# A change to a kernel

A Trainium2 kernel in Tile. Each change is traced through the code before it is run; then its result is given, and at the end why.

## The inputs

From the reference program:

~~~python
D_MODEL = 1024
BATCH = 1
SEQ = 512
DEPTH = 2
N_HEADS = 16
HEAD_DIM = D_MODEL // N_HEADS
HD = N_HEADS * HEAD_DIM
D_FF = ((8 * D_MODEL + 3 * 256 - 1) // (3 * 256)) * 256
PLE_DIM = 256
BLOCK_Q = 128
N_A = DEPTH // 2
N_B = DEPTH - N_A
EPS = 1e-6
kernel_name = 'yoco_stickbreak_fox_hybrid'
_drawn_inputs = setup_inputs
def setup_inputs(seed: int = 0) -> dict:
    key = jax.random.key(seed)
    ks = jax.random.split(key, 20)
    f32 = jnp.float32
    def w(k, shape, fan_in, extra=1.0):
        return jax.random.normal(k, shape, f32) * (fan_in ** -0.5) * extra
    def gain(k, shape):
        return 1.0 + 0.05 * jax.random.normal(k, shape, f32)
    res_scale = (2.0 * DEPTH) ** -0.5
    return {
        'x': jax.random.normal(ks[0], (BATCH, SEQ, D_MODEL), f32),
        'p': jax.random.normal(ks[1], (DEPTH, BATCH, SEQ, PLE_DIM), f32),
        'attn_norm_g': gain(ks[2], (DEPTH, D_MODEL)),
        'sb_w_qkv': w(ks[3], (N_A, D_MODEL, 3 * HD), D_MODEL),
        'sb_w_o': w(ks[4], (N_A, HD, D_MODEL), HD, res_scale),
        'shared_norm_g': gain(ks[5], (D_MODEL,)),
        'shared_w_kvf': w(ks[6], (D_MODEL, 2 * HD + N_HEADS), D_MODEL),
        'shared_b_f': 0.1 * jax.random.normal(ks[7], (N_HEADS,), f32),
        'shared_k_norm_g': gain(ks[8], (HEAD_DIM,)),
        'fox_w_q': w(ks[9], (N_B, D_MODEL, HD), D_MODEL),
        'fox_q_norm_g': gain(ks[10], (N_B, HEAD_DIM)),
        'fox_w_o': w(ks[11], (N_B, HD, D_MODEL), HD, res_scale),
        'ffn_norm_g': gain(ks[12], (DEPTH, D_MODEL)),
        'ffn_w_gu': w(ks[13], (DEPTH, D_MODEL, 2 * D_FF), D_MODEL),
        'ffn_w_d': w(ks[14], (DEPTH, D_FF, D_MODEL), D_FF, res_scale),
        'ple_norm_g': gain(ks[15], (DEPTH, D_MODEL)),
        'ple_w_gate': w(ks[16], (DEPTH, D_MODEL, D_MODEL), D_MODEL),
        'ple_w_proj': w(ks[17], (DEPTH, PLE_DIM, D_MODEL), PLE_DIM, res_scale),
    }
def setup_inputs(seed=0):
    import zlib
    import numpy as np
    out = dict(_drawn_inputs(seed))
    spreads = {}
    factors = {'attn_norm_g': 2.671,
     'shared_norm_g': 3.205,
     'shared_b_f': 5.806,
     'shared_k_norm_g': 8.0,
     'fox_q_norm_g': 6.839,
     'ple_norm_g': 8.0}
    for name, (base, spread) in spreads.items():
        noise = np.random.default_rng([zlib.crc32(name.encode()), seed]).standard_normal(out[name].shape)
        drawn = base * np.exp(spread * noise) if base else spread * noise
        out[name] = __import__('jax').numpy.asarray(drawn.astype(out[name].dtype))
    for name, factor in factors.items():
        out[name] = (out[name] * factor).astype(out[name].dtype)
    return out
~~~

## The kernel

This version passes the check below.

~~~python
from contextlib import ExitStack, nullcontext
import numpy as np
import concourse.bass as bass
import concourse.tile as tile
from concourse import mybir
from concourse.masks import make_identity
from concourse._compat import with_exitstack
F32 = mybir.dt.float32
F32R = mybir.dt.float32r
AF = mybir.ActivationFunctionType
ALU = mybir.AluOpType
PSUM = bass.MemoryType.PSUM
P = 128
S = 512
ND = 8
NF = 22
NH = 16
NP = 8
EPS = 1e-6
EXPLN = "natural_log_exp_and_others"
HALVES = [(0, 256), (256, 256)]
FULL = [(0, 512)]
G_ATTN = (0, 32)
G_FFN = (8, 40)
G_PLE = (16, 48)
G_SHARED = 24
C_KG, C_QG, C_BF = 56, 57, 58
NG = 60
WO_SPLIT = 4
I32 = mybir.dt.int32
BF16 = mybir.dt.bfloat16
def run(steps):
    while True:
        try:
            next(steps)
        except StopIteration as e:
            return e.value
class Filler:
    def __init__(self):
        self.queue = []
    def add(self, name, steps):
        self.queue.append((name, steps))
    def pump(self, n):
        while n > 0 and self.queue:
            try:
                next(self.queue[0][1])
                n -= 1
            except StopIteration:
                self.queue.pop(0)
                n -= 1
    def finish(self, name):
        while any(q[0] == name for q in self.queue):
            self.pump(1)
    def drain(self):
        while self.queue:
            self.pump(1)
@with_exitstack
def trunk(ctx, tc, xT, pT, small, wf, wall, out, dump=None):
    nc = tc.nc
    dump = dump or {}
    const = ctx.enter_context(tc.tile_pool(name="const", bufs=1))
    res = ctx.enter_context(tc.tile_pool(name="res", bufs=1))
    wpool = ctx.enter_context(tc.tile_pool(name="wpool", bufs=3))
    tp = ctx.enter_context(tc.tile_pool(name="tp", bufs=4))
    ppool = {}
    dpool = ctx.enter_context(tc.tile_pool(name="dpool", bufs=1, space=bass.MemoryType.DRAM))
    sm = const.tile([P, NG], F32, name="sm")
    h = []
    for k in range(ND):
        h.append(res.tile([P, S], F32, name=f"h{k}", tag=f"h{k}"))
    nc.sync.dma_start(h[0], xT[:, :S])
    raw0 = wpool.tile([P, 1024], F32, name="raw0", tag="raw", bufs=2)
    nc.sync.dma_start(raw0[:, :512], wall[0, :, :512])
    nc.sync.dma_start(sm, small)
    nc.sync.dma_start(raw0[:, 512:], wall[0, :, 512:])
    ident = const.tile([P, P], F32, name="ident")
    make_identity(nc, ident)
    identb = const.tile([P, P], BF16, name="identb")
    nc.vector.tensor_copy(identb, ident)
    masks = []
    for i, (op, fill) in enumerate(((ALU.is_gt, -1.0e30), (ALU.is_ge, 1.0e30))):
        mf = tp.tile([P, S], F32, name="mf", tag="ta")
        nc.gpsimd.memset(mf[:, :P], 0.0)
        nc.gpsimd.affine_select(out=mf[:, :P], in_=mf[:, :P], pattern=[[1, P]], compare_op=op,
                                fill=fill, base=0, channel_multiplier=-1)
        mb = const.tile([P, P], BF16, name=f"mask{i}")
        nc.vector.tensor_copy(mb, mf[:, :P])
        masks.append(mb)
    one = const.tile([P, 1], F32, name="one")
    nc.vector.memset(one, 1.0)
    gq8 = const.tile([P, 1], F32, name="gq8")
    nc.vector.tensor_scalar_mul(gq8, sm[:, C_QG:C_QG + 1], -0.125)
    def table(name):
        tc.keep_in_program_order(nc.scalar.preload_act_table_set(name))
    def minus(out, a, b):
        nc.vector.tensor_tensor(out, a, b.bitcast(F32), ALU.subtract)
    raws, units = {0: raw0}, {}
    gains = {}
    state = {"unit": 0, "block": 0, "low": "vector"}
    NU = wall.shape[0]
    def fetch(u):
        raws[u] = wpool.tile([P, 1024], F32, name=f"raw{u}", tag="raw", bufs=2)
        nc.sync.dma_start(raws[u], wall[u])
    def load_unit(u):
        if u not in raws:
            fetch(u)
        raw = raws.pop(u)
        wh = wpool.tile([P, 1024], F32R, name=f"wh{u}", tag="wh", bufs=WBUFS)
        wl = wpool.tile([P, 1024], F32R, name=f"wl{u}", tag="wl", bufs=WBUFS)
        if u in gains:
            cols = gains[u]
            n = 1024 // len(cols)
            for k, col in enumerate(cols):
                c, g = slice(k * n, (k + 1) * n), sm[:, col:col + 1]
                nc.scalar.activation(wh[:, c], raw[:, c], AF.Copy, scale=g)
                nc.vector.scalar_tensor_tensor(wl[:, c], raw[:, c], g, wh[:, c].bitcast(F32),
                                               ALU.mult, ALU.subtract)
        elif u == 0:
            for c in (slice(0, 512), slice(512, 1024)):
                nc.scalar.copy(wh[:, c], raw[:, c])
                minus(wl[:, c], raw[:, c], wh[:, c])
        else:
            nc.scalar.copy(wh, raw)
            if state["low"] == "dma":
                nc.scalar.activation(wl, raw, AF.Copy, scale=-1.0)
                nc.gpsimd.dma_start(wl, wall[u], accum_op=ALU.add)
            else:
                minus(wl, raw, wh)
        units[u] = (wh, wl)
    def block(b, nb=1, last=None):
        u = b // 8
        while state["unit"] <= min(u + AHEAD if last is None else last, NU - 1):
            load_unit(state["unit"])
            state["unit"] += 1
        wh, wl = units[u]
        c = (b % 8) * P
        return wh[:, c:c + nb * P], wl[:, c:c + nb * P]
    def take(n):
        b = state["block"]
        state["block"] = b + n
        return b
    bh = [res.tile([P, ND, S], F32R, name=f"bh{i}", tag=f"bh{i}") for i in range(2)]
    bl = [res.tile([P, ND, S], F32R, name=f"bl{i}", tag=f"bl{i}") for i in range(2)]
    acc = res.tile([P, S], F32, name="acc")
    def emit_x(k, buf, gcol, square=True, c0=0, cn=S):
        c = slice(c0, c0 + cn)
        xh, xl, x = bh[buf][:, k, c], bl[buf][:, k, c], h[k][:, c]
        if gcol is None:
            nc.scalar.copy(xh, x)
            minus(xl, x, xh)
        else:
            g = sm[:, gcol + k:gcol + k + 1]
            nc.scalar.activation(xh, x, AF.Copy, scale=g)
            nc.vector.scalar_tensor_tensor(xl, x, g, xh.bitcast(F32), ALU.mult, ALU.subtract)
        if square:
            add_square(k, c0, cn)
    def add_square(k, c0=0, cn=S):
        c = slice(c0, c0 + cn)
        if k == 0:
            nc.scalar.activation(acc[:, c], h[k][:, c], AF.Square)
        else:
            sq = tp.tile([P, S], F32, name="sq", tag="ta")
            nc.scalar.activation(sq[:, :cn], h[k][:, c], AF.Square)
            nc.vector.tensor_tensor(acc[:, c], acc[:, c], sq[:, :cn], ALU.add)
    def newton(m, n, i):
        r = tp.tile([P, n], F32, name="r", tag=f"r{i}")
        u = tp.tile([P, n], F32, name="u", tag=f"u{i}")
        nc.vector.tensor_single_scalar(u.bitcast(I32), m.bitcast(I32), 1, op=ALU.arith_shift_right)
        nc.vector.tensor_scalar(r.bitcast(I32), u.bitcast(I32), -1.0, float(0x5F3759DF),
                                op0=ALU.mult, op1=ALU.add)
        for _ in range(3):
            nc.vector.tensor_tensor(u, r, r, ALU.mult)
            nc.vector.scalar_tensor_tensor(u, u, -0.5, m, ALU.mult, ALU.mult)
            nc.vector.scalar_tensor_tensor(r, u, 1.5, r, ALU.add, ALU.mult)
        return r
    def pin(mm, first):
        if first:
            tc.keep_in_program_order(mm)
    def norm_sums(pool=None, tag="d"):
        ps = (pool or ppool["d"]).tile([P, S], F32, name="ssq", tag=tag)
        for j in range(4):
            pin(nc.tensor.matmul(ps[:, j:j + 1], acc[:, j * P:(j + 1) * P], one, start=True, stop=True),
                j == 0)
        m = tp.tile([P, 4], F32, name="m", tag="m")
        nc.vector.tensor_scalar(m, ps[:, :4], 1.0 / 1024, EPS, op0=ALU.mult, op1=ALU.add)
        return m, newton(m, 4, 4)
    def norm_spread(r, pool, tag):
        pb = pool.tile([P, S], F32, name="pb", tag=tag)
        for j in range(4):
            pin(nc.tensor.matmul(pb[:, j * P:(j + 1) * P], r[:, j:j + 1].to_broadcast([P, P]), ident,
                                 start=True, stop=True), j == 0)
        rb = tp.tile([P, S], F32, name="rb", tag="rb", bufs=1)
        nc.scalar.copy(rb, pb)
        return rb
    def norm_bounce(r):
        row = dpool.tile([4, P], F32, name="row", tag="row", bufs=2)
        nc.sync.dma_start(row.rearrange("j p -> p j"), r)
        rb = tp.tile([P, S], F32, name="rb", tag="rb", bufs=1)
        nc.sync.dma_start(rb, row.rearrange("j p -> (j p)").unsqueeze(0).to_broadcast([P, S]))
        return rb
    def mm3(ps, wblk, xh, xl, first, last):
        wh, wl = wblk
        nc.tensor.matmul(ps, wh, xh, start=first, stop=False)
        nc.tensor.matmul(ps, wh, xl, start=False, stop=False)
        nc.tensor.matmul(ps, wl, xh, start=False, stop=last)
    def dense_steps(b0, xs, c0=0, cn=S):
        ps = ppool["d"].tile([P, S], F32, name="ps", tag="d")
        for i, (xh, xl) in enumerate(xs):
            mm3(ps[:, :cn], block(b0 + i), xh[:, c0:c0 + cn], xl[:, c0:c0 + cn],
                i == 0, i == len(xs) - 1)
            if i < len(xs) - 1:
                yield
        return ps
    def dense(*args):
        return run(dense_steps(*args))
    def operand(buf, ks=range(ND)):
        return [(bh[buf][:, k, :], bl[buf][:, k, :]) for k in ks]
    def grow(n, ps, c0=0, cn=S):
        nc.vector.tensor_tensor(h[n][:, c0:c0 + cn], h[n][:, c0:c0 + cn], ps[:, :cn], ALU.add)
    def ffn(layer, buf, g_next):
        last = layer == 1
        with tc.tile_pool(name=f"pf{layer}", bufs=8, space=PSUM, reuse_waits="tile") as ppool["d"], \
                tc.tile_pool(name=f"ffn{layer}", bufs=1, reuse_waits="tile") as fp, \
                tc.tile_pool(name=f"fft{layer}", bufs=2, reuse_waits="tile") as ft:
            NO = NF - ND
            eh = fp.tile([P, NO, S], F32R, name="eh")
            el = fp.tile([P, NO, S], F32R, name="el")
            acts = operand(1 - buf) + [(eh[:, f, :], el[:, f, :]) for f in range(NO)]
            xs = operand(buf)
            table("silu_and_others")
            rb = None
            waiting = []
            def gated():
                f, g, u = waiting.pop(0)
                s = ft.tile([P, S], F32, name="s", tag="s")
                nc.vector.tensor_tensor(s, g, rb, ALU.mult)
                nc.scalar.activation(s, s, AF.Silu)
                nc.vector.tensor_tensor(s, s, u, ALU.mult)
                nc.vector.tensor_tensor(s, s, rb, ALU.mult)
                ah, al = acts[f]
                nc.scalar.copy(ah, s)
                minus(al, s, ah)
            for f in range(NF):
                g = dense(take(8), xs)
                u = dense(take(8), xs)
                waiting.append((f, g, u))
                if f == 0:
                    m, r = norm_sums()
                elif f == 1:
                    rb = norm_bounce(r)
                    gated()
                    gated()
                else:
                    gated()
            table("sigmoid_and_others")
            pf = ft.tile([P, 2, S], F32, name="pf", tag="pf", bufs=1)
            ph = ft.tile([P, 2, S], F32R, name="ph", tag="ph", bufs=1)
            pl = ft.tile([P, 2, S], F32R, name="pl", tag="pl", bufs=1)
            nc.sync.dma_start(pf, pT[layer].rearrange("p (k s) -> p k s", k=2))
            nc.scalar.copy(ph, pf)
            minus(pl, pf, ph)
            for n in range(ND):
                grow(n, dense(take(NF), acts))
                emit_x(n, buf, G_PLE[layer])
            dumph(f"h_ffn{layer}")
            px = [(ph[:, k, :], pl[:, k, :]) for k in range(2)]
            def open_gate(pg):
                s = ft.tile([P, S], F32, name="s", tag="s")
                nc.vector.tensor_tensor(s, pg, rb, ALU.mult)
                nc.scalar.activation(s, s, AF.Sigmoid)
                return s
            def close_gate(n, s, pp):
                cn = S // len(pp)
                for c0, ps in pp:
                    c = slice(c0, c0 + cn)
                    nc.vector.tensor_tensor(s[:, c], s[:, c], ps[:, :cn], ALU.mult)
                    nc.vector.tensor_tensor(h[n][:, c], h[n][:, c], s[:, c], ALU.add)
                    if last:
                        nc.sync.dma_start(out[:, n * S + c0:n * S + c0 + cn], h[n][:, c])
                    else:
                        emit_x(n, 1 - buf, g_next, True, c0, cn)
            blocks = [take(10) for n in range(ND)]
            def project(n):
                return [(c0, dense(blocks[n], px, c0, cn)) for c0, cn in (HALVES if n == ND - 1 else FULL)]
            def gate(n):
                return dense(blocks[n] + 2, xs)
            pp0 = project(0)
            pg0 = gate(0)
            m, r = norm_sums()
            pg1 = gate(1)
            pp1 = project(1)
            rb = norm_bounce(r)
            close_gate(0, open_gate(pg0), pp0)
            close_gate(1, open_gate(pg1), pp1)
            for n in range(2, ND - 2):
                s = open_gate(gate(n))
                close_gate(n, s, project(n))
            ss = [open_gate(gate(n)) for n in (ND - 2, ND - 1)]
            for n, s in zip((ND - 2, ND - 1), ss):
                close_gate(n, s, project(n))
            dumph(f"h_ple{layer}")
    def dumph(name):
        if name in dump:
            for k in range(ND):
                nc.sync.dma_start(dump[name][:, k * S:(k + 1) * S], h[k])
    def attention(layer, buf):
        stick = layer == 0
        mask = masks[layer]
        xs = operand(buf)
        with tc.tile_pool(name=f"pa{layer}", bufs=1, space=PSUM, reuse_waits="tile") as pa, \
                tc.tile_pool(name=f"pz{layer}", bufs=ZB[layer], space=PSUM, reuse_waits="tile") as pz, \
                tc.tile_pool(name=f"pd{layer}", bufs=3, space=PSUM, reuse_waits="tile") as ppool["d"], \
                tc.tile_pool(name=f"at1{layer}", bufs=1, reuse_waits="tile") as a1, \
                tc.tile_pool(name=f"at2{layer}", bufs=2, reuse_waits="tile") as a2:
            w3h = a1.tile([P, 512], F32R, name="w3h")
            w3l = a1.tile([P, 512], F32R, name="w3l")
            w2h = a1.tile([P, 640], F32R, name="w2h")
            w2l = a1.tile([P, 640], F32R, name="w2l")
            w1h = a1.tile([P, 256], F32R, name="w1h")
            w1l = a1.tile([P, 256], F32R, name="w1l")
            nc.gpsimd.memset(w2h[:, 512:640].bitcast(F32), 0.0)
            nc.gpsimd.memset(w2l[:, 512:640].bitcast(F32), 0.0)
            vq = {}
            tok = {}
            def by_token(emit, banks=(), between=None, passes=((0, 1), (2, 3))):
                b = take(32)
                banks = list(banks)
                for sts in passes:
                    pss = [(banks.pop(0) if banks else bank("d"))() for _ in sts]
                    for k in range(ND):
                        wh, wl = block(b + 4 * k, 4, b // 8 + 3 if sts[-1] < 3 else None)
                        for st, ps in zip(sts, pss):
                            xh, xl = (x[:, st * P:(st + 1) * P] for x in xs[k])
                            nc.tensor.matmul(ps, xh, wh, start=k == 0, stop=False)
                            nc.tensor.matmul(ps, xh, wl, start=False, stop=False)
                            nc.tensor.matmul(ps, xl, wh, start=False, stop=k == ND - 1)
                            if st != sts[-1] or k < ND - 1:
                                yield
                    if sts[-1] < 3 and between is not None:
                        between()
                    for st, ps in zip(sts, pss):
                        emit(st, ps)
                    if sts[-1] < 3:
                        yield
            def values(q, banks=(), **how):
                for a in range(2):
                    if q == 0:
                        t = (bh, bl)[a][1 - buf][:, 4:8, :]
                        vq[a] = t.rearrange("p t (a b d) -> p t a b d", a=4, b=2)
                    else:
                        vq[2 + a] = a2.tile([P, 4, 4, 2, 64], F32R, name="v", tag="v")
                def emit(st, ps):
                    rc = tok["r"][:, st:st + 1]
                    for a in range(2):
                        src = ps[:, a * 256:a * 256 + 256].rearrange("p (a d) -> p a d", a=4)
                        vh, vl = (vq[2 * q + a][:, st, :, i, :] for i in range(2))
                        nc.scalar.activation(vh, src, AF.Copy, scale=rc)
                        nc.vector.scalar_tensor_tensor(vl, src, rc, vh.bitcast(F32),
                                                       ALU.mult, ALU.subtract)
                yield from by_token(emit, banks, **how)
            def bank(tag):
                pool, bufs = {"d": (ppool["d"], 3), "v": (pa, 1), "t": (pa, TB[layer]), "n": (pz, 1),
                              "z": (pz, ZB[layer])}[tag]
                return lambda: pool.tile([P, S], F32, name="pb", tag=tag, bufs=bufs)
            if stick:
                v0 = values(0, (bank("v"), bank("t"), bank("t")), passes=((0, 1, 2, 3),))
                for _ in range(4 * (ND - 1)):
                    next(v0)
                _, r = norm_sums(pz, "z")
                tok["r"] = r
                for sign in (1, -1):
                    tok[sign] = a1.tile([P, 4], F32, name=f"rq{sign + 1}")
                    nc.vector.tensor_scalar_mul(tok[sign], r, sign * 0.125)
                run(v0)
                rb = norm_spread(r, pz, "z")
            oh, ol = bh[1 - buf], bl[1 - buf]
            if not stick:
                wfr = tp.tile([P, S], F32, name="wfr", tag="ta")
                nc.sync.dma_start(wfr[:, :P], wf)
                w3 = wfr[:, :P].rearrange("p (k n) -> p k n", k=8)
                nc.vector.tensor_tensor(
                    w3, w3, sm[:, G_SHARED:G_SHARED + 8].unsqueeze(2).to_broadcast([P, 8, 16]), ALU.mult)
                wfs = tp.tile([P, S], F32R, name="wfs", tag="ta")[:, :384].rearrange("p (k n) -> p k n", k=8)
                nc.gpsimd.memset(wfs.bitcast(F32), 0.0)
                nc.scalar.copy(wfs[:, :, :16], w3)
                minus(wfs[:, :, 32:48], w3, wfs[:, :, :16])
            def forget():
                fps = bank("t")()
                for k in range(ND):
                    last = k == ND - 1
                    if not last:
                        nc.tensor.matmul(fps[:48], wfs[:, k, :], xs[k][0], start=k == 0, stop=False)
                    nc.tensor.matmul(fps[:16], wfs[:, k, :16], xs[k][1], start=False, stop=False)
                    if last:
                        nc.tensor.matmul(fps[:48], wfs[:, k, :], xs[k][0], start=False, stop=True)
                zf = a2.tile([P, S], F32, name="zf", tag="w", bufs=WB[layer])
                nc.scalar.copy(zf[:16], fps[32:48])
                nc.vector.tensor_tensor(zf[:16], zf[:16], fps[:16], ALU.add)
                yield
                nc.vector.tensor_tensor(zf[:16], zf[:16], tok["rb"][:16], ALU.mult)
                nc.vector.tensor_scalar_add(zf[:16], zf[:16], sm[:16, C_BF:C_BF + 1])
                ef = a2.tile([P, S], F32, name="ef", tag="w", bufs=WB[layer])
                nc.scalar.activation(ef[:16], zf[:16], AF.Abs)
                nc.scalar.activation(ef[:16], ef[:16], AF.Exp, scale=-1.0)
                nc.scalar.activation(ef[:16], ef[:16], AF.Ln, bias=1.0)
                nc.vector.scalar_tensor_tensor(zf[:16], zf[:16], 0.0, ef[:16], ALU.min, ALU.subtract)
                gex = a2.tile([P, S], F32, name="gex", tag="w", bufs=WB[layer])[:16]
                nc.vector.tensor_tensor_scan(gex, zf[:16], zf[:16], 0.0, ALU.add, ALU.bypass)
                nc.vector.tensor_tensor(gex, zf[:16], gex, ALU.subtract)
                if "gex" in dump:
                    nc.sync.dma_start(dump["gex"], gex)
                gdram = dpool.tile([16, S], F32, name="gdram")
                nc.gpsimd.dma_start(gdram, gex)
                tok["g"] = gdram
            dd = {}
            def put(p, qs, qsc, ks, ksc):
                qd = [a2.tile([P, S], F32R, name="qd", tag="qd", bufs=4) for _ in range(2)]
                kd = [a2.tile([P, S], F32R, name="kd", tag="kd", bufs=4) for _ in range(2)]
                ke = [a2.tile([P, S], F32R, name="ke", tag="ke", bufs=4) for _ in range(2)]
                mine = [slice(0, 64), slice(64, 128)]
                other = [slice(64, 128), slice(0, 64)]
                def sc(s, i):
                    return s if isinstance(s, float) else s[mine[i]]
                def split(hi, hp, lo, lp, x, scale):
                    for i in range(2):
                        nc.scalar.activation(hi[i][hp[i]], x[mine[i]], AF.Copy, scale=sc(scale, i))
                    for i in range(2):
                        nc.vector.scalar_tensor_tensor(lo[i][lp[i]], x[mine[i]], sc(scale, i),
                                                       hi[i][hp[i]].bitcast(F32), ALU.mult, ALU.subtract)
                def put_q(qs):
                    split(qd, mine, qd, other, qs, qsc)
                def put_k(ks):
                    split(ke, mine, kd, mine, ks, ksc)
                    for i in range(2):
                        for a, b in ((kd, ke), (ke, kd)):
                            nc.gpsimd.dma_start(a[i][other[i]].bitcast(F32), b[i][mine[i]].bitcast(F32))
                k = yield from ks
                put_k(k)
                yield
                q = yield from qs
                put_q(q)
                for i in range(2):
                    dd[2 * p + i] = (qd[i], kd[i], ke[i])
            def qk(p):
                kb, qb = take(8), take(8)
                def keys():
                    ps = yield from dense_steps(kb, xs)
                    t = tp.tile([P, S], F32, name="kr", tag="ta")
                    nc.vector.tensor_tensor(t, ps, rb, ALU.mult)
                    return t
                yield from put(p, dense_steps(qb, xs), 1.0, keys(), 1.0)
            qn = {}
            def group(g, before=None, after=None):
                t = a2.tile([P, 4, 512], F32, name="qn", tag="qn", bufs=1)
                qn[g] = t
                def emit(st, ps):
                    flat = ps.rearrange("p (a d) -> p a d", a=8)
                    sq = tp.tile([P, 8, 64], F32, name="sqn", tag="ta")
                    nc.scalar.activation(sq, flat, AF.Square)
                    mm = tp.tile([P, 8], F32, name="mm", tag="mm")
                    nc.vector.tensor_reduce(mm, sq, mybir.AxisListType.X, ALU.add)
                    nc.vector.tensor_scalar(mm, mm, 1.0 / 64, tok["em"][:, st:st + 1],
                                            op0=ALU.mult, op1=ALU.add)
                    r2 = tp.tile([P, 8], F32, name="r2", tag="r2")
                    u2 = tp.tile([P, 8], F32, name="u2", tag="u2")
                    nc.scalar.activation(r2, mm, AF.Ln)
                    nc.scalar.activation(r2, r2, AF.Exp, scale=-0.5)
                    nc.vector.tensor_tensor(u2, r2, r2, ALU.mult)
                    nc.vector.scalar_tensor_tensor(u2, u2, -0.5, mm, ALU.mult, ALU.mult)
                    nc.vector.scalar_tensor_tensor(r2, u2, 1.5, r2, ALU.add, ALU.mult)
                    nc.vector.tensor_tensor(t[:, st].rearrange("p (a d) -> p a d", a=8), flat,
                                            r2.unsqueeze(2).to_broadcast([P, 8, 64]), ALU.mult)
                if before is None:
                    yield from by_token(emit)
                else:
                    steps = by_token(emit, (bank("d"), bank("d"), bank("n"), bank("d")), before)
                    for _ in range(3 * ND):
                        yield next(steps)
                    after()
                    yield from steps
            def expand(p):
                def turned(what):
                    c = (what == "k") * 256 + (p % 2) * P
                    def f():
                        ps = bank("n")()
                        for st in range(4):
                            nc.tensor.transpose(ps[:, st * P:(st + 1) * P],
                                                qn[p // 2][:, st, c:c + P], ident)
                        return ps
                        yield
                    return f()
                yield from put(p, turned("q"), gq8, turned("k"), sm[:, C_KG:C_KG + 1])
            def scores(zt, c, n, d, j, s0):
                qd, kd, ke = d
                t = slice(j * P, (j + 1) * P)
                nc.tensor.matmul(zt[:, c:c + n], qd[:, t], ke[:, s0:s0 + n], start=True, stop=False)
                nc.tensor.matmul(zt[:, c:c + n], qd[:, t], kd[:, s0:s0 + n], start=False, stop=False)
                cm = c + j * P - s0
                nc.tensor.matmul(zt[:, cm:cm + P], identb, mask, start=False, stop=True)
            TILES = [[(0, 0, 512)], [(1, 0, 384)], [(2, 0, 256), (3, 256, 128)]]
            ww = {}
            def front(hd):
                d = dd.pop(hd)
                ws = {}
                if not stick:
                    gb = a2.tile([P, S], F32, name="gb", tag="gb")
                    nc.gpsimd.dma_start(gb, gdram[hd:hd + 1, :].to_broadcast([P, S]))
                for ti, segs in enumerate(TILES):
                    n = sum(sg[2] for sg in segs)
                    z = pz.tile([P, S], F32, name="z", tag="z")
                    if ti == 2:
                        scores(z, 128, 256, d, 3, 256)
                    scores(z, 0, segs[0][2], d, segs[0][0], segs[0][0] * P)
                    z = z[:, :n]
                    w = a2.tile([P, S], F32, name="w", tag="w", bufs=WB[layer])
                    if stick:
                        e = tp.tile([P, S], F32, name="e", tag="ta")
                        for out, sign in ((e, -1), (w, 1)):
                            for j, c, m in segs:
                                nc.scalar.activation(out[:, c:c + m], z[:, c:c + m], AF.Sigmoid,
                                                     scale=tok[sign][:, j:j + 1])
                        for j, c, m in segs:
                            nc.vector.tensor_tensor_scan(e[:, c:c + m], e[:, c:c + m], e[:, c:c + m], 1.0,
                                                         ALU.mult, ALU.bypass)
                            nc.vector.tensor_tensor(w[:, c + 1:c + m], w[:, c + 1:c + m],
                                                    e[:, c:c + m - 1], ALU.mult)
                    else:
                        mx = a2.tile([P, 4], F32, name="mx", tag="mx", bufs=4)
                        ns = len(segs)
                        for si, (j, c, m) in enumerate(segs):
                            nc.vector.tensor_tensor_reduce(
                                w[:, c:c + m], z[:, c:c + m], gb[:, j * P:], 1.0, 3.0e38,
                                ALU.add, ALU.min, mx[:, si:si + 1])
                        for si, (j, c, m) in enumerate(segs):
                            nc.scalar.activation(w[:, c:c + m], w[:, c:c + m], AF.Exp, scale=-1.0,
                                                 bias=mx[:, si:si + 1], accum_out=mx[:, 2 + si:3 + si])
                        nc.vector.reciprocal(mx[:, 2:2 + ns], mx[:, 2:2 + ns])
                        for si, (j, c, m) in enumerate(segs):
                            nc.scalar.activation(w[:, c:c + m], w[:, c:c + m], AF.Copy,
                                                 scale=mx[:, 2 + si:3 + si])
                    for j, c, m in segs:
                        ws[j] = (w, c)
                    if ti < 2:
                        yield
                ww[hd] = ws
            at = {}
            def back(hd):
                ws = ww.pop(hd)
                p, i = hd // 2, hd % 2
                if i == 0:
                    at[p] = a2.tile([P, S], F32, name="at", tag="at", bufs=1)
                po = pa.tile([P, S], F32, name="po", tag="v")
                v = vq[hd // 4]
                def blk(j, s):
                    w, c = ws[j]
                    return w[:, c + (s - j) * P:c + (s - j + 1) * P]
                groups = [
                    ([(j, 3) for j in range(4)], w3h, w3l, [(3, 0, 512)]),
                    ([(j, 2) for j in range(3)] + [(0, 0)], w2h, w2l, [(2, 0, 384), (0, 384, 256)]),
                    ([(0, 1), (1, 1)], w1h, w1l, [(1, 0, 256)]),
                ]
                def turn(gi):
                    blks, th, tl, uses = groups[gi]
                    n = len(blks) * P
                    pt = pa.tile([P, S], F32, name="pt", tag="t", bufs=TB[layer])
                    for bi, (j, s) in enumerate(blks):
                        nc.tensor.transpose(pt[:, bi * P:(bi + 1) * P], blk(j, s), ident)
                    nc.scalar.copy(th[:, :n], pt[:, :n])
                    minus(tl[:, :n], pt[:, :n], th[:, :n])
                def product(gi, low):
                    blks, th, tl, uses = groups[gi]
                    for s, c, m in uses:
                        vv = v[:, s, hd % 4].rearrange("p a d -> p (a d)")
                        nc.tensor.matmul(po[:, :m], vv, (tl if low else th)[:, c:c + m],
                                         start=gi == 0 and not low, stop=gi == 2 and low)
                turn(0)
                yield
                turn(1)
                yield
                product(0, False)
                yield
                turn(2)
                yield
                product(1, False)
                product(0, True)
                yield
                product(2, False)
                product(1, True)
                product(2, True)
                mine = slice(64 * i, 64 * i + 64)
                other = slice(64 - 64 * i, 128 - 64 * i)
                a = at[p]
                nc.scalar.copy(a[mine], po[other])
                if p == NP - 1:
                    nc.vector.tensor_tensor(oh[mine, p, :], a[mine], po[mine], ALU.add)
                nc.vector.tensor_tensor(a[mine], a[mine], po[mine], ALU.add)
                if p == NP - 1:
                    minus(ol[mine, p, :], a[mine], oh[mine, p, :])
                elif i == 1:
                    nc.scalar.copy(oh[:, p, :], a)
                    minus(ol[:, p, :], a, oh[:, p, :])
            state["low"] = LOW[layer]
            fill = Filler()
            if stick:
                run(qk(0))
            else:
                def sums():
                    m, tok["r"] = norm_sums(pz, "z")
                    tok["em"] = a1.tile([P, 4], F32, name="em")
                    nc.vector.tensor_scalar_mul(tok["em"], m, EPS)
                    next(gates)
                def spread():
                    tok["rb"] = norm_spread(tok["r"], pz, "z")
                    run(gates)
                gates = forget()
                run(group(0, sums, spread))
                gdram = tok["g"]
                run(expand(0))
            for e in attn_order(layer)[2:]:
                i = int(e[1:])
                if e == "e7":
                    continue
                fill.add(e, qk(i) if e[0] == "p" else expand(i) if e[0] == "e" else
                         group(i) if e[0] == "g" else values(i, (bank("v"),) if i == 0 else ()))
            def first_part():
                for n in range(ND):
                    ps = yield from dense_steps(take(WO_SPLIT), operand(1 - buf, range(WO_SPLIT)))
                    grow(n, ps)
                    yield
            for hd in range(LEAD[layer]):
                run(front(hd))
                if hd + 1 < LEAD[layer]:
                    fill.finish(f"p{LEAD[layer] // 2}")
            with (tc.manual_schedule(engines={mybir.EngineType.PE}) if PIN[layer] else nullcontext()):
                for hd in range(NH):
                    if hd == 2 * WO_SPLIT:
                        fill.add("wo", first_part())
                    if not stick and hd == NH - 5:
                        at_ = [i for i, q in enumerate(fill.queue) if q[0] == "e6"]
                        fill.queue.insert(at_[0] + 1 if at_ else 0, ("e7", expand(7)))
                    nxt = hd + LEAD[layer]
                    if nxt < NH:
                        fill.finish(f"{'p' if stick else 'e'}{nxt // 2}")
                        f = front(nxt)
                    else:
                        f = iter(())
                    if hd % 8 == 0:
                        fill.finish(f"v{hd // 8}")
                    g = back(hd)
                    less = LESS[layer] if hd >= NH // 2 else 0
                    for what, n in STEPS[layer]:
                        next(f if what == "f" else g, None)
                        fill.pump(n - (less > 0 and n > 1))
                        less -= n > 1
                    run(g)
            fill.drain()
            state["low"] = "vector"
            if "o" in dump:
                nc.sync.dma_start(dump["o"].rearrange("p (k s) -> p k s", k=8), oh.bitcast(F32))
            late = operand(1 - buf, range(WO_SPLIT, NP))
            bs = [take(len(late)) for n in range(ND)]
            early = []
            for n in range(3):
                ps = ppool["d"].tile([P, S], F32, name="ps", tag="d")
                for i, (xh, xl) in enumerate(late[:-1]):
                    mm3(ps, block(bs[n] + i), xh, xl, i == 0, False)
                early.append(ps)
            for n in range(ND):
                if n < len(early):
                    ps = early[n]
                    mm3(ps, block(bs[n] + len(late) - 1), *late[-1], False, True)
                else:
                    ps = dense(bs[n], late)
                grow(n, ps)
                emit_x(n, buf, G_FFN[layer])
            dumph(f"h_att{layer}")
    for i, b in enumerate(unit_kinds(1)):
        if b is not None:
            ks = [2 * int(b[1]), 2 * int(b[1]) + 1]
            gains[U_LAYER1 + i] = ([G_SHARED + k for k in ks] if b[0] == "v" else
                                   [c + k for k in ks for c in (G_ATTN[1], G_SHARED)])
    with tc.tile_pool(name="pw", bufs=1, space=PSUM, reuse_waits="tile") as pw:
        junk = pw.tile([P, P], F32, name="junk")
        for _ in range(WARM):
            nc.tensor.transpose(junk, ident, ident)
    table("sigmoid_and_others")
    for k in range(1, ND):
        nc.sync.dma_start(h[k], xT[:, k * S:(k + 1) * S])
        if k == 1:
            fetch(1)
    for k in range(ND):
        emit_x(k, 0, G_ATTN[0], False)
        if k in (0, 4):
            load_unit(state["unit"])
            state["unit"] += 1
    for k in range(ND):
        add_square(k)
    attention(0, 0)
    ffn(0, 0, None)
    if "stop1" in dump:
        return
    table(EXPLN)
    attention(1, 1)
    ffn(1, 1, None)
WARM = 16
AHEAD = 3
WBUFS = 4
LOW = ("vector", "vector")
ZB = (2, 1)
TB = (2, 2)
WB = (9, 4)
LEAD = (2, 1)
PIN = (0, 0)
LESS = (0, 4)
STEPS = [
    [("g", 1), ("f", 1), ("g", 1), ("g", 1), ("f", 2), ("g", 1), ("g", 2), ("f", 1), ("g", 2)],
    [("f", 1), ("f", 2), ("g", 2), ("f", 2), ("g", 1), ("g", 1), ("g", 1), ("g", 2), ("g", 1)],
]
def attn_order(layer):
    if layer == 0:
        return ["v0", "p0", "p1", "p2", "p3", "p4", "v1", "p5", "p6", "p7"]
    return ["g0", "e0", "v0", "e1", "g1", "e2", "e3", "g2", "e4", "v1", "e5", "g3", "e6", "e7"]
def unit_kinds(layer):
    r = []
    for e in attn_order(layer):
        r += {"v": ["v0", "v1", "v2", "v3"], "g": ["g0", "g1", "g2", "g3"], "e": []}[e[0]]
    return r
U_ATT = 24 + 8
U_FFN = 44 + 22
U_PLE = 10
U_LAYER1 = U_ATT + U_FFN + U_PLE
def tiles(w):
    K, N = w.shape
    return w.reshape(K // P, P, N // P, P).transpose(0, 2, 1, 3)
def layout(i):
    f = {k: np.asarray(v) for k, v in i.items()}
    blocks = []
    def ntile(t, n):
        blocks.extend(t[k, n] for k in range(t.shape[0]))
    def attn(layer, wq, wk, wv, wo):
        tq, tk, tv, to = map(tiles, (wq, wk, wv, wo))
        for e in attn_order(layer):
            i = int(e[1:])
            for k in range(ND):
                for t, n in {"v": [(tv, 4)], "g": [(tq, 2), (tk, 2)]}.get(e[0], []):
                    blocks.extend(t[k, n * i + j] for j in range(n))
            if e[0] == "p":
                ntile(tk, i)
                ntile(tq, i)
        for ks in (range(WO_SPLIT), range(WO_SPLIT, NP)):
            for n in range(ND):
                blocks.extend(to[k, n] for k in ks)
    for layer in range(2):
        if layer == 0:
            w = f["sb_w_qkv"][0]
            attn(0, w[:, :1024], w[:, 1024:2048], w[:, 2048:], f["sb_w_o"][0])
        else:
            w = f["shared_w_kvf"]
            attn(1, f["fox_w_q"][0], w[:, :1024], w[:, 1024:2048], f["fox_w_o"][0])
        tgu, td = tiles(f["ffn_w_gu"][layer]), tiles(f["ffn_w_d"][layer])
        for t in range(NF):
            ntile(tgu, t)
            ntile(tgu, NF + t)
        for n in range(ND):
            ntile(td, n)
        tg, tp = tiles(f["ple_w_gate"][layer]), tiles(f["ple_w_proj"][layer])
        for n in range(ND):
            ntile(tp, n)
            ntile(tg, n)
    wall = np.stack(blocks).reshape(-1, 8, P, P).transpose(0, 2, 1, 3).reshape(-1, P, 1024)
    def back(a, n):
        return a[::-1].T.reshape(n, P, S).transpose(1, 0, 2).reshape(P, n * S)
    def cols(g):
        return g.reshape(ND, P).T
    small = np.zeros((P, NG), np.float32)
    for l in range(2):
        for nm, c in (("attn_norm_g", G_ATTN), ("ffn_norm_g", G_FFN), ("ple_norm_g", G_PLE)):
            small[:, c[l]:c[l] + ND] = cols(f[nm][l])
    small[:, G_SHARED:G_SHARED + ND] = cols(f["shared_norm_g"])
    small[:, C_KG] = np.tile(f["shared_k_norm_g"], 2)
    small[:, C_QG] = np.tile(f["fox_q_norm_g"][0], 2)
    small[:NH, C_BF] = f["shared_b_f"]
    wfl = f["shared_w_kvf"][:, 2048:].reshape(ND, P, NH).transpose(1, 0, 2).reshape(P, ND * NH)
    c = np.ascontiguousarray
    return {
        "in_x_dram": c(back(f["x"][0], ND)),
        "in_p_dram": c(np.stack([back(f["p"][l, 0], 2) for l in range(2)])),
        "in_small_dram": small,
        "in_wf_dram": c(wfl),
        "in_w_dram": c(wall),
    }
def kernel(**inputs):
    import concourse.bacc as _bacc
    from concourse.bass_utils import run_bass_kernel_spmd as _run
    nc = _bacc.Bacc("TRN2", target_bir_lowering=False, num_devices=1)
    arrays = layout(inputs)
    args = [nc.dram_tensor(n, a.shape, mybir.dt.from_np(a.dtype), kind="ExternalInput").ap()
            for n, a in arrays.items()]
    o = nc.dram_tensor("out_0_dram", (P, ND * S), F32, kind="ExternalOutput").ap()
    with tile.TileContext(nc) as tc:
        trunk(tc, *args, o)
    r = _run(nc, [arrays], core_ids=[0])
    got = r.results[0]["out_0_dram"]
    return np.ascontiguousarray(
        got.reshape(P, ND, S).transpose(2, 1, 0).reshape(S, ND * P)[::-1])[None]
~~~

## The check

Each version is built for the chip and then run in the instruction-level simulator with its race detector on. The run must end, and the outputs must be finite and agree with the reference within bounds. A version can fail by a data race, a semaphore race, a deadlock, NaN or inf, wrong values, a read of memory that it has not written, or a refusal by the build. The simulator fills memory that was never written with NaN and refuses most reads of bytes that still belong to an earlier tile. Tile gives a tile its slot at its first write; tiles of one tag take their slots in the order in which the code first writes them, while other ready work may be reordered; a deadlock over slots is found when the kernel is built.

## Change 1, to the kernel above

~~~diff
--- before.py
+++ after.py
@@ -83,8 +83,9 @@
         nc.gpsimd.memset(mf[:, :P], 0.0)
         nc.gpsimd.affine_select(out=mf[:, :P], in_=mf[:, :P], pattern=[[1, P]], compare_op=op,
                                 fill=fill, base=0, channel_multiplier=-1)
-        mb = const.tile([P, P], BF16, name=f"mask{i}")
-        nc.vector.tensor_copy(mb, mf[:, :P])
+        mb = const.tile([P, 2 * P], BF16, name=f"mask{i}")
+        for c in (0, P):
+            nc.vector.tensor_copy(mb[:, c:c + P], mf[:, :P])
         masks.append(mb)
     one = const.tile([P, 1], F32, name="one")
     nc.vector.memset(one, 1.0)
@@ -495,9 +496,9 @@
                 t = slice(j * P, (j + 1) * P)
                 nc.tensor.matmul(zt[:, c:c + n], qd[:, t], ke[:, s0:s0 + n], start=True, stop=False)
                 nc.tensor.matmul(zt[:, c:c + n], qd[:, t], kd[:, s0:s0 + n], start=False, stop=False)
-                cm = c + j * P - s0
-                nc.tensor.matmul(zt[:, cm:cm + P], identb, mask, start=False, stop=True)
-            TILES = [[(0, 0, 512)], [(1, 0, 384)], [(2, 0, 256), (3, 256, 128)]]
+            def hide(zd):
+                nc.tensor.matmul(zd, identb, mask[:, :zd.shape[1]], start=False, stop=True)
+            TILES = [[(0, 0, 512)], [(1, 0, 384)], [(3, 0, 128), (2, 128, 256)]]
             ww = {}
             def front(hd):
                 d = dd.pop(hd)
@@ -509,9 +510,14 @@
                     n = sum(sg[2] for sg in segs)
                     z = pz.tile([P, S], F32, name="z", tag="z")
                     if ti == 2:
-                        scores(z, 128, 256, d, 3, 256)
-                    scores(z, 0, segs[0][2], d, segs[0][0], segs[0][0] * P)
-                    z = z[:, :n]
+                        scores(z, 0, 256, d, 3, 256)
+                        scores(z, 256, 256, d, 2, 256)
+                        z = z[:, P:]
+                        hide(z[:, :2 * P])
+                    else:
+                        scores(z, 0, n, d, segs[0][0], segs[0][0] * P)
+                        z = z[:, :n]
+                        hide(z[:, :P])
                     w = a2.tile([P, S], F32, name="w", tag="w", bufs=WB[layer])
                     if stick:
                         e = tp.tile([P, S], F32, name="e", tag="ta")
@@ -682,7 +688,7 @@
     with tc.tile_pool(name="pw", bufs=1, space=PSUM, reuse_waits="tile") as pw:
         junk = pw.tile([P, P], F32, name="junk")
         for _ in range(WARM):
-            nc.tensor.transpose(junk, ident, ident)
+            tc.keep_in_program_order(nc.tensor.transpose(junk, ident, ident))
     table("sigmoid_and_others")
     for k in range(1, ND):
         nc.sync.dma_start(h[k], xT[:, k * S:(k + 1) * S])
~~~

### Trace

1. The hunks, in order.
- Masks: each `mask{i}` grows from `[P, P]` to `[P, 2 * P]` BF16. Two VectorE copies, at columns 0 and 128, fill it from `mf[:, :P]`.
- `scores`: the closing mask matmul moves to a new `hide(zd)`, which takes `mask[:, :zd.shape[1]]`. The third entry of `TILES` becomes `[(3, 0, 128), (2, 128, 256)]`.
- `front`: for `ti == 2`, scores go to z columns 0:256 (j=3) and 256:512 (j=2). Then z is narrowed to `z[:, P:]`, and one `hide` covers 256 columns. Other tiles call `hide(z[:, :P])`. The PSUM tag is "z".
- Warm-up: the 16 `junk` transposes are passed through `tc.keep_in_program_order`.

2. Masks. Are both halves written before they are read? `for c in (0, P)` writes 0:128 and 128:256, and both precede `masks.append(mb)`. `hide` reads `mask[:, :128]` or `mask[:, :256]`, so every byte it reads has been written. `mf` takes two reads before its slot rotates, and Tile tracks both. `identb` [128,128] and a BF16 moving operand of 256 columns are legal, since N is at most 512.

3. Space. The masks grow by 256 B each, 512 B per partition in all. Layer 1 attention in bytes per partition, padding to 32 B:
- res: 16384 (h) + 65536 (bh, bl) + 2048 (acc) = 83968.
- wpool: 8192 (raw) + 16384 + 16384 = 40960.
- tp: 8192 (ta) + 2048 (rb) + six small tags at 4 × 32 = 768, making 11008.
- const: 256 + 512 + 256 + 2 × 512 + 32 + 32 = 2112.
- at1: 4096 + 5120 + 2048 + 32 (em) = 11296.
- at2: 16384 (v) + 24576 (qd, kd, ke) + 8192 (w) + 8192 (qn) + 4096 (gb) + 2048 (at) + 128 (mx) = 63616.

The sum is 83968 + 40960 + 11008 + 2112 + 11296 + 63616 = 212960. The Trainium skill's SBUF page leaves about 208 KiB, 212992 B. The printed tiles fit with 32 B to spare. Any further reservation is not printed, so a small risk of a refusal stays open. Layer 0 attention drops em, mx, gb and qn and adds five w slots and two rq tiles, so it is smaller. The ffn has 57344 + 4096 + 12288 = 73728 over the same base of 138048, 211776, which also fits.

4. Tiles 0 and 1. `scores(z, 0, n, d, segs[0][0], segs[0][0] * P)` gives for ti=0: j=0, s0=0, n=512. For ti=1 it gives j=1, s0=128, n=384. The old mask column was `c + j*P - s0`, which is 0 in both cases, and `hide(z[:, :P])` writes 0:128. Written bits: the first matmul starts and sets 0:n, the second adds, and `hide` with `start=False` finds the bits set and adds. These two tiles keep their values.

5. Tile 2, layout. `scores(z, 0, 256, d, 3, 256)` puts keys 256:511 of query block 3 in z 0:256, so the useful keys 384:511 land at 128:256. `scores(z, 256, 256, d, 2, 256)` puts keys 256:511 of block 2 in z 256:512. After `z = z[:, P:]`, segment 3 is at 0:128 and segment 2 at 128:384, matching `(3, 0, 128), (2, 128, 256)`. Both diagonals are then adjacent at view columns 0:256, and the doubled mask has the right pattern for each. The geometry is right. All 512 fp32 columns are one 2 KiB bank, within bounds.

6. Tile 2, consumers. Is `w` indexed consistently? `ws[j] = (w, c)` gives ws[3]=(w,0) and ws[2]=(w,128). `blk(2,3)` reads 256:384, `blk(2,2)` reads 128:256 and `blk(3,3)` reads 0:128, all inside the 384 columns written. In layer 1, `gb[:, j * P:]` has 128 columns for j=3 and 256 for j=2, equal to m. `mx` uses columns 0:2 and 2:4 by position. Sigmoid scales use `tok[sign][:, j:j + 1]` by j. These reads close.

7. Tile 2, written bits. Does the joint `hide` add onto both score blocks? In code order, all on one bank and all four quadrants:
- Matmul A, j=3 with ke, `start=True`: bits cleared, 0:256 written, bits 0:256 set.
- Matmul B, j=3 with kd, `start=False`: adds at 0:256.
- Matmul C, j=2 with ke, `start=True` on 256:512. The Trainium skill's PSUM page states that a starting matmul clears the bits, not the data, over the entire 2 KiB bank in the quadrants it writes. Bits 0:256 become clear, and only 256:512 are set.
- Matmul D, j=2 with kd: adds at 256:512.
- `hide`, `start=False`, on physical columns 128:384. At 256:384 the bits are set, so the mask is added. At 128:256 the bits are clear, so the mask overwrites the finished j=3 scores.

The diagonal block of query block 3 therefore becomes the mask alone: 0 where kept, and ±1e30 where hidden.

8. Was this hazard present before? The old `scores` issued each segment's mask matmul before the next `start=True`. Block 3's group had taken its last addition by then, and the later clear changed bits but no data. Moving the mask past matmul C creates the fault.

9. Could reordering rescue it? A/B and C/D write disjoint columns; suppose C/D came first. Then A clears 256:512, and `hide` overwrites the j=2 diagonal at 256:384. If the pairs interleave as A, C, B, D, B finds clear bits and replaces A's product. Whichever start comes second destroys the other group's bits, so every schedule loses something.

10. Size of the error, and is it finite? In layer 0, sigmoid of 0 × scale is 0.5 and sigmoid of a scaled −1e30 is 0 (or 1 in `e`). Every kept weight in block 3 becomes a power of one half, independent of q and k, for all 16 heads. In layer 1, the mask value 0 leaves only `gb` in the min and exp. The row minimum and the sum stay finite: the last row still meets its diagonal under `is_ge`, so the reciprocal is of a positive sum. In layer 0, where `is_gt` leaves the last row empty, w is 0. No NaN arises. The 128 tokens of block 3 lose their content scores in both layers, and in layer 0 `attn_norm_g` scaled by 2.671 makes the true scores far from 0, so the residual changes well beyond rounding.

11. Races and hangs. `hide` and the sigmoid reads use the same tile z, and Tile orders the PE write before the ScalarE read of that bank. The slot count for "z" is unchanged, with one tile per ti. The `junk` transposes depend only on `ident`, and pinning them in code order puts nothing before its own producer, so no cycle appears. Their output is never read.

12. Weighing. The bank-wide clear by matmul C before the joint `hide` is certain on every schedule and gives finite wrong scores. The space total leaves a narrow chance of an earlier refusal, but the printed tiles fit. Whether the builder objects to a second start while block 3's group is still open is not shown. The forecast is wrong values.

Verdict before the run: it gives wrong values (chance of passing: 3 in 100).

### Result

The version was refused by the build.

~~~text
ValueError: Not enough space for pool "at21" with 62.125 kb per partition, max_allocated=0 in MemoryType.SB. There was 62 kb per partition left
  Pool allocated at kernel.py:315
  line 807, in kernel: trunk(tc, *args, o)
~~~

## Trying a fix

The message gives "at21", opened in layer 1 attention, a need of 62.125 kb, which is 63616 bytes and equals step 3's count of that pool. Only 62 kb, 63488 bytes, was left, so 128 bytes are missing; step 3's margin of 32 was 160 too high. The line that widens `mask{i}` to `[P, 2 * P]` costs 256 bytes for each of two masks and sets this off. A repair has to free at least 128 bytes. The `mm`, `r2` and `u2` tags inherit four slots of 32 bytes each and serve only short statistics in `emit`, so two slots each free 192 bytes and keep the doubled masks. Step 7's written-bits fault is hidden behind the refusal: only one start may occur in tile 2's bank, and the joint mask must survive it.

~~~diff
--- before.py
+++ after.py
@@ -459,10 +459,10 @@
                     sq = tp.tile([P, 8, 64], F32, name="sqn", tag="ta")
                     nc.scalar.activation(sq, flat, AF.Square)
-                    mm = tp.tile([P, 8], F32, name="mm", tag="mm")
+                    mm = tp.tile([P, 8], F32, name="mm", tag="mm", bufs=2)
                     nc.vector.tensor_reduce(mm, sq, mybir.AxisListType.X, ALU.add)
                     nc.vector.tensor_scalar(mm, mm, 1.0 / 64, tok["em"][:, st:st + 1],
                                             op0=ALU.mult, op1=ALU.add)
-                    r2 = tp.tile([P, 8], F32, name="r2", tag="r2")
-                    u2 = tp.tile([P, 8], F32, name="u2", tag="u2")
+                    r2 = tp.tile([P, 8], F32, name="r2", tag="r2", bufs=2)
+                    u2 = tp.tile([P, 8], F32, name="u2", tag="u2", bufs=2)
                     nc.scalar.activation(r2, mm, AF.Ln)
                     nc.scalar.activation(r2, r2, AF.Exp, scale=-0.5)
@@ -492,11 +492,11 @@
                     return f()
                 yield from put(p, turned("q"), gq8, turned("k"), sm[:, C_KG:C_KG + 1])
-            def scores(zt, c, n, d, j, s0):
+            def scores(zt, c, n, d, j, s0, start=True, stop=False):
                 qd, kd, ke = d
                 t = slice(j * P, (j + 1) * P)
-                nc.tensor.matmul(zt[:, c:c + n], qd[:, t], ke[:, s0:s0 + n], start=True, stop=False)
-                nc.tensor.matmul(zt[:, c:c + n], qd[:, t], kd[:, s0:s0 + n], start=False, stop=False)
-            def hide(zd):
-                nc.tensor.matmul(zd, identb, mask[:, :zd.shape[1]], start=False, stop=True)
+                nc.tensor.matmul(zt[:, c:c + n], qd[:, t], ke[:, s0:s0 + n], start=start, stop=False)
+                nc.tensor.matmul(zt[:, c:c + n], qd[:, t], kd[:, s0:s0 + n], start=False, stop=stop)
+            def hide(zd, first=False):
+                nc.tensor.matmul(zd, identb, mask[:, :zd.shape[1]], start=first, stop=not first)
             TILES = [[(0, 0, 512)], [(1, 0, 384)], [(3, 0, 128), (2, 128, 256)]]
             ww = {}
@@ -511,8 +511,8 @@
                     z = pz.tile([P, S], F32, name="z", tag="z")
                     if ti == 2:
-                        scores(z, 0, 256, d, 3, 256)
-                        scores(z, 256, 256, d, 2, 256)
+                        hide(z[:, P:3 * P], True)
+                        scores(z, 0, 256, d, 3, 256, False)
+                        scores(z, 256, 256, d, 2, 256, False, True)
                         z = z[:, P:]
-                        hide(z[:, :2 * P])
                     else:
                         scores(z, 0, n, d, segs[0][0], segs[0][0] * P)
~~~

The three tags free 192 bytes against 128 missing, leaving 64. In tile 2 the joint mask now comes first with the only start, which clears the bank's bits. Both score pairs overlap its columns, so they stay behind it; they add where bits are set and overwrite first at 0:128 and 384:512, in either order of the pairs. The new risks are an uncounted byte, a build objection to additions outside the starting columns, and the fewer statistics slots, whose waits point only backwards. Chance of passing: 84 in 100.

The patched version stopped with an error in the simulator.

~~~text
RuntimeError: I-498: start=False matmul into z_496 accumulates into some of its elements and overwrites others (their has_written bits differ): an earlier matmul of the group wrote a different footprint
~~~

### A second try, on top of the first

The first try cured the space refusal, since the build now passes, but its second part fell short. I-498 says that one `start=False` matmul into z_496 would add to some elements and overwrite others. The joint mask, first with the only start, set bits at 128:384 of tile 2 and left the rest clear. The j=3 product on 0:256 then met clear bits at 0:128 and set bits at 128:256; the j=2 product on 256:512 met the same mixture. This repair keeps the joint mask, with one start and uniform bits under every later matmul. The j=3 product must start on 0:256, the j=2 product overwrite the wholly clear 256:512 without a start, and the mask add last on set columns. The first matmuls of the two pairs are also kept in program order.

~~~diff
--- before.py
+++ after.py
@@ -492,11 +492,12 @@
                     return f()
                 yield from put(p, turned("q"), gq8, turned("k"), sm[:, C_KG:C_KG + 1])
-            def scores(zt, c, n, d, j, s0, start=True, stop=False):
+            def scores(zt, c, n, d, j, s0, start=True):
                 qd, kd, ke = d
                 t = slice(j * P, (j + 1) * P)
-                nc.tensor.matmul(zt[:, c:c + n], qd[:, t], ke[:, s0:s0 + n], start=start, stop=False)
-                nc.tensor.matmul(zt[:, c:c + n], qd[:, t], kd[:, s0:s0 + n], start=False, stop=stop)
-            def hide(zd, first=False):
-                nc.tensor.matmul(zd, identb, mask[:, :zd.shape[1]], start=first, stop=not first)
+                pin(nc.tensor.matmul(zt[:, c:c + n], qd[:, t], ke[:, s0:s0 + n], start=start, stop=False),
+                    j > 1)
+                nc.tensor.matmul(zt[:, c:c + n], qd[:, t], kd[:, s0:s0 + n], start=False, stop=False)
+            def hide(zd):
+                nc.tensor.matmul(zd, identb, mask[:, :zd.shape[1]], start=False, stop=True)
             TILES = [[(0, 0, 512)], [(1, 0, 384)], [(3, 0, 128), (2, 128, 256)]]
             ww = {}
@@ -511,8 +512,8 @@
                     z = pz.tile([P, S], F32, name="z", tag="z")
                     if ti == 2:
-                        hide(z[:, P:3 * P], True)
-                        scores(z, 0, 256, d, 3, 256, False)
-                        scores(z, 256, 256, d, 2, 256, False, True)
+                        scores(z, 0, 256, d, 3, 256)
+                        scores(z, 256, 256, d, 2, 256, False)
                         z = z[:, P:]
+                        hide(z[:, :2 * P])
                     else:
                         scores(z, 0, n, d, segs[0][0], segs[0][0] * P)
~~~

The j=3 start clears the bank and sets 0:256, and its second product adds there. The j=2 pair first overwrites the clear 256:512 and then adds. The mask overlaps both pairs, follows them and finds only set bits at 128:384, so no matmul meets mixed bits. The pinned matmuls wait only on earlier code, so a deadlock is unlikely. The remaining risk is that the simulator objects to a first write without a start beside an open group. Chance of passing: 85 in 100.

The patched version passed the check.

The passing run confirms that the pools fit and that one start with the mask last gives right values; it was not run on a chip. The patch cures both faults and keeps the joint mask. It gives up two of four slots each for `mm`, `r2` and `u2`, and some scheduling freedom at tile 2. No run tested the pins alone. Two slots for `m` and `u4` would free 128 B.

"only one start may occur" holds only while the joint mask is kept: the kernel before had two starts, each mask added before the next start.

## Why change 1 failed

The deciding rule comes from the message: a pool must fit in what remains beside the pools still open. Before the change, single masks in the always-live `const` pool left 64000 B, so the fullest phase fitted with 384 B over.

The second rule is the Trainium skill's PSUM page's: a start clears the written bits of the whole bank in the quadrants it writes, and a later matmul without a start adds where a bit is set and overwrites where it is clear. The old order protected the scores, since each segment's mask was added before the next start. The simulator also refused one matmul of the first try that would do both.

On a chip. The build refuses this version, so no program exists and nothing reaches a chip.

The trace in hindsight. Step 3 went wrong. It formed the right size for `at2`, then set its total of 212960 B against "about 208 KiB, 212992 B" and wrote "The printed tiles fit with 32 B to spare." It treated an approximate figure as an exact limit.

The message implies a total of 149344 + 63488 = 212832 B, if the trace's 149344 B for the other pools is right. That is 160 B under the assumed limit; nothing printed says where they go. A 32 B margin after 512 B of growth should have ranked as the leading risk, since the refusal comes before any value is computed. Step 12 called it narrow.

The fault of step 7 follows from the PSUM page, but no run reached it: the first try had already removed the second start. By the rule in the first try's message the simulator would have stopped at that `hide` at the latest, whose columns 128:256 are clear and 256:384 set, so the wrong values that step 12 forecast would not have been the result there either. The patched version does without it too, since `scores(z, 256, 256, d, 2, 256, False)` leaves the bits of 0:256 set.

To carry over. When a change enlarges a tile in a pool that stays live throughout, add up the fullest phase in bytes, and treat a remainder of a few hundred bytes or less against an "about 208 KiB" limit as undecided until the build has shown the exact figure.
